# A change to a kernel

A Trainium2 kernel in raw Bass. Each change is traced through the code before it is run; then its result is given, and at the end why.

## The inputs

From the reference program:

~~~python
D_MODEL = 1024
BATCH = 1
SEQ = 1024
DEPTH = 1
DEC_BATCH = 8
DEC_SEQ = 1
PAST_LEN = 8192
PAGE_SIZE = 128
N_META = 16
MIX_WIDTH = D_MODEL
CONV_CH = MIX_WIDTH // 2
CONV_WIDTH = 3
RET_HEADS = 4
QK_DIM = (MIX_WIDTH // 2) // RET_HEADS
V_DIM = (MIX_WIDTH // 2) // RET_HEADS
RET_WIDTH = RET_HEADS * V_DIM
CHUNK = 128
D_FF = 4 * D_MODEL
ROPE_BASE = 10000.0
EPS = 1e-6
IN_WIDTHS = (CONV_CH, CONV_CH, CONV_CH, RET_HEADS * QK_DIM, RET_HEADS * QK_DIM, RET_WIDTH, RET_WIDTH)
IN_TOTAL = sum(IN_WIDTHS)
SPLITS = tuple(int(s) for s in np.cumsum(IN_WIDTHS)[:-1])
kernel_name = "hymba_conv_retention_decode_step"
_drawn_inputs = setup_inputs
def setup_inputs(seed: int = 0) -> dict:
    key = jax.random.key(seed)
    ks = jax.random.split(key, 16)
    f32 = jnp.float32
    return {
        "x_prompt": jax.random.normal(ks[0], (BATCH, SEQ, D_MODEL), f32),
        "x_sample": jax.random.normal(ks[1], (DEC_BATCH, DEC_SEQ, D_MODEL), f32),
        "cache_conv": jax.random.normal(ks[2], (DEPTH, DEC_BATCH, CONV_WIDTH - 1, CONV_CH), f32),
        "state_ret": 0.5 * jax.random.normal(ks[3], (DEPTH, DEC_BATCH, RET_HEADS, QK_DIM, V_DIM), f32),
        "meta_tokens": jax.random.normal(ks[4], (N_META, D_MODEL), f32),
        "norm_mix": 1.0 + 0.02 * jax.random.normal(ks[5], (DEPTH, D_MODEL), f32),
        "w_in": jax.random.normal(ks[6], (DEPTH, D_MODEL, IN_TOTAL), f32) * D_MODEL ** -0.5,
        "conv_w": jax.random.normal(ks[7], (DEPTH, CONV_WIDTH, CONV_CH), f32) * CONV_WIDTH ** -0.5,
        "w_out": jax.random.normal(ks[8], (DEPTH, MIX_WIDTH, D_MODEL), f32) * MIX_WIDTH ** -0.5,
        "norm_mlp": 1.0 + 0.02 * jax.random.normal(ks[9], (DEPTH, D_MODEL), f32),
        "w_up": jax.random.normal(ks[10], (DEPTH, D_MODEL, D_FF), f32) * D_MODEL ** -0.5,
        "w_down": jax.random.normal(ks[11], (DEPTH, D_FF, D_MODEL), f32) * D_FF ** -0.5,
        "norm_final": 1.0 + 0.02 * jax.random.normal(ks[12], (D_MODEL,), f32),
    }
def setup_inputs(seed=0):
    import zlib
    import numpy as np
    out = dict(_drawn_inputs(seed))
    spreads = {}
    factors = {'norm_mlp': 3.573, 'norm_final': 2.859}
    for name, (base, spread) in spreads.items():
        noise = np.random.default_rng([zlib.crc32(name.encode()), seed]).standard_normal(out[name].shape)
        drawn = base * np.exp(spread * noise) if base else spread * noise
        out[name] = __import__('jax').numpy.asarray(drawn.astype(out[name].dtype))
    for name, factor in factors.items():
        out[name] = (out[name] * factor).astype(out[name].dtype)
    return out
~~~

## The kernel

This version passes the check below. Parts that the changes do not touch are left out, as marked.

~~~python
from contextlib import ExitStack
import concourse.bass as bass
import numpy as np
from concourse import mybir
from concourse.alu_op_type import AluOpType as ALU
F32 = mybir.dt.float32
F32R = mybir.dt.float32r
ACT = mybir.ActivationFunctionType
P = 128
D = 1024
META = 16
SEQ = 1024
# ... lines 13 to 40 left out
HALF = (COLS - META) // 2
TQ = HALF // 2
SEQ_OUT = [(n, l) for n in range(KT) for l in ((0, 1) if n < 4 else (1, 0))]
GROUPS = len(SEQ_OUT)
A_OP = ((0, 0), 1, (0, 1), 2, 0, (1, 1), 3)
BANK = (0, 1, 0, 1, 2, 1, 2)
STARTS = (True, True, False, False, True, False, False)
UNITS = DFF // P // 2
LASTU = UNITS - 1
BLOCKS = 8
DN = [(b, n, (0, 1)) for b in range(BLOCKS) for n in range(4 if b < BLOCKS - 1 else 1)] + [(BLOCKS - 1, n, (t,)) for t in range(2) for n in range(1, 4)]
ND = len(DN)
NW = 4 * BLOCKS
FINAL_AT = {(NW, 3): 0, (NW + 1, 0): 1, (NW + 1, 5): 2, (NW + 2, 3): 3}
NORM_AT = {(NW + 1, 1): 0, (NW + 1, 3): 1, (NW + 2, 1): 2, (NW + 2, 6): 3}
def dn_slot(wi):
    return wi - NW + 4 if wi >= NW - 2 else 1 if wi > 4 and wi % 2 else 0
ACC = [[(4, 1), (5, 1), (6, 1), (7, 1)], [(0, 1), (7, 0), (1, 1), (2, 1)], [(0, 0), (3, 1), (1, 0), (2, 0)], [(3, 0), (4, 0), (5, 0), (6, 0)]]
OF_STEP = (None, 1, 0, 3, 3, 2, 1)
FIRST_AT = (2, 3, 4, 6)
# ... lines 61 to 68 stand in the diff
def unit_cols(n, t):
    return wide(t) if n < 2 else wide(t, CONV0) if n < 4 else narrow(t)
def narrow(t):
# ... lines 72 to 80 stand in the diff
    return half - 15 if 15 <= half <= 15 + XT else None
def tok(i):
    return P * i, min(P * i + P, COLS)
def program(nc, io):
    ctx = ExitStack()
    with ctx:
        place = [16512]
        def at(name, shape, dt, offset):
            return nc.alloc_sbuf_tensor_at(name, [P, *shape], dt, offset=offset)
        def region(size):
            here = place[0]
            place[0] = here + -(-size // 32) * 32
            assert place[0] <= 229344, place[0]
            return here
        def sem(name):
            return ctx.enter_context(nc.semaphore(name))
        W4 = 4 * COLS
        a = region(2 * KT * W4)
        x_hi = at("x_hi", [KT, COLS], F32R, a)
# ... lines 100 to 175 left out
        std_row = [at("std_row0", [2, TQ], F32, o2 + 12288), at("std_row1", [2, TQ], F32, O_END)]
# ... lines 177 to 181 left out
        a1 = at("a1", [4, HALF], F32, o2)
# ... lines 183 to 213 left out
        pair = [ctx.enter_context(nc.psum_tensor(f"pair{i}", [P, 2, 512], F32)) for i in range(4)]
        bank = [pair[i // 2][:, i % 2, :] for i in range(8)]
        MAIN = bank[0:3]
        O_B, SC_B, KT_B, S_B, SMP_B = bank[3:8]
        XT_B = [(bank[3], bank[4]), (bank[5], bank[6])]
        x_in = [sem(f"x_in{i}") for i in range(3)]
        raw_in = [sem(f"raw_in{i}") for i in range(4)]
        ident_in, prm_in, tab_in, rope_in = sem("ident_in"), sem("prm_in"), sem("tab_in"), sem("rope_in")
        vs_out, state_in, vbc_in, gain_in = sem("vs_out"), sem("state_in"), sem("vbc_in"), sem("gain_in")
        state_out, S_out, conv_out = sem("state_out"), sem("S_out"), sem("conv_out")
        y_stored = [sem(f"y_stored{i}") for i in range(4)]
        const_set, prm_t, prm_ready = sem("const_set"), sem("prm_t"), sem("prm_ready")
        xT_done, xhi_done, xlo_done = sem("xT_done"), sem("xhi_done"), sem("xlo_done")
        ssqx_done, stdx_done, rstdx_done, diag_done = sem("ssqx_done"), sem("stdx_done"), sem("rstdx_done"), sem("diag_done")
        rope_ready = sem("rope_ready")
        w_gained, w_high, w_ready = sem("w_gained"), sem("w_high"), sem("w_ready")
        main_done, main_read = sem("main_done"), sem("main_read")
        rot_added, q_ready, u_ready, gate_ready = sem("rot_added"), sem("q_ready"), sem("u_ready"), sem("gate_ready")
        conv_done = sem("conv_done")
        score_done, masked, ktok_ready = sem("score_done"), sem("masked"), sem("ktok_ready")
        o_done, o_read, Sinc_done, S_ready = sem("o_done"), sem("o_read"), sem("Sinc_done"), sem("S_ready")
        std_ready, o_normed, yT_done, y_ready = sem("std_ready"), sem("o_normed"), sem("yT_done"), sem("y_ready")
        ksmp_ready, state_dec, state_new = sem("ksmp_ready"), sem("state_dec"), sem("state_new")
        smp_done, smp_read, qsmp_set, qsmp_ready = sem("smp_done"), sem("smp_read"), sem("qsmp_set"), sem("qsmp_ready")
        silu_done, vtail_ready = sem("silu_done"), sem("vtail_ready")
        yhi_done, ylo_done = sem("yhi_done"), sem("ylo_done")
        ctail_done, ctailT_done, crows_ready = sem("ctail_done"), sem("ctailT_done"), sem("crows_ready")
        xs_done, h_done, hsq_done, ssq_done = sem("xs_done"), sem("h_done"), sem("hsq_done"), sem("ssq_done")
        sum_done, std2_done, r_moved, rstd2_done, r_in = sem("sum_done"), sem("std2_done"), sem("r_moved"), sem("rstd2_done"), sem("r_in")
        one_done, t1_done, t2_done, t3_done, t4_done = sem("one_done"), sem("t1_done"), sem("t2_done"), sem("t3_done"), sem("t4_done")
        op_high, op_low = [sem(f"op_high{i}") for i in range(7)], [sem(f"op_low{i}") for i in range(7)]
        h_saved = [sem(f"h_saved{n}") for n in range(KT)]
        up_in, up_sums, up_high, up_ready = [sem("up_in0"), sem("up_in1")], sem("up_sums"), sem("up_high"), sem("up_ready")
        up_done, s1_done, x_copied, up_read = sem("up_done"), sem("s1_done"), sem("x_copied"), sem("up_read")
        up_scaled, mid_set, mid_sums = sem("up_scaled"), sem("mid_set"), sem("mid_sums")
# ... lines 249 to 255 stand in the diff
            "fT_done", "fsq_done", "fstd_done", "frstd_done", "f_ready"))
        dve_own, passed = sem("dve_own"), sem("passed")
        def stores(passes, parity):
            return 16 * ((passes + 1 - parity) // 2)
        def wait_alone(engine, semaphore, value):
            engine.wait_ge(semaphore, value)
            engine.sem_inc(passed, 1)
        w_in_t = io["w_in"][0].rearrange("(k p) n -> p k n", p=P)
        w_out_t = io["w_out"][0].rearrange("(k p) n -> p k n", p=P)
        w_up_t = io["w_up"][0].rearrange("(k p) n -> p k n", p=P)
        w_down_t = io["w_down"][0].rearrange("(k p) n -> p k n", p=P)
        xp, xs, meta = io["x_prompt"][0], io["x_sample"], io["meta_tokens"]
        IN_TILES = [K0, Q0, U0, C0, G0, B0]
        K_ORDER = [k for k in range(KT) if k != HEADS - 1] + [HEADS - 1]
        def raw_loaded_in(h, n):
            return 16 * (2 + n // 3) + 32 * h
        def half_bank(i):
            return bank[BANK[i]]
        def out_pair(gi):
            return pair[gi % 3 if gi < 12 else 3 if gi == 12 else (gi - 1) % 3]
        def final_bank(i):
            return pair[(3, 2, 3, 2, 3, 2, 1, 0, 3)[i]]
# ... lines 278 to 284 left out
        def _(sp):
            def load_x(i):
# ... lines 287 to 293 left out
                elif i == XT - 1:
# ... lines 295 to 375 left out
            def load_mid(m):
# ... lines 377 to 384 left out
                if b == 0:
                    sp.wait_ge(up_done, 7 * LASTU + j // 2 + 1)
                elif b == 1:
                    sp.wait_ge(up_done, 7 * UNITS)
                else:
                    sp.wait_ge(dn_done, 28 * (b - 1))
                sp.dma_start(m_raw[b % 2][j][:, :, :], m_dram[2 * b:2 * b + 2, :, j, :].rearrange("u p c -> p u c")).then_inc(mid_in[j], 16)
            def load_h(n, i):
                which = (1, 0, 3, 2)[i]
                f, l = n + 4 * (which // 2), which % 2
                if n:
                    sp.wait_ge(dn_read, 7 * (n - 1) + FIRST_AT[i])
# ... lines 397 to 399 left out
            for q in range(LASTU):
# ... lines 401 to 406 left out
                if q == LASTU - 1:
                    sp.wait_ge(up_ready, 7 * LASTU)
# ... lines 409 to 413 left out
            store_row(LASTU, 0)
# ... lines 415 to 418 left out
            store_row(LASTU, 6)
            store_row(LASTU, 2)
# ... lines 421 to 426 left out
            for wi in range(NW):
                b, n = wi // 4, wi % 4
                if wi + 2 < NW:
# ... lines 430 to 434 left out
                if b < BLOCKS - 1:
                    for j in ((2,), (3, 4), (5, 6), ())[n] if b == 0 else ((0, 1, 2), (3, 4), (5, 6), ())[n]:
                        load_mid(7 * (b + 1) + j)
                if wi == 1:
                    store_sums(LASTU)
            sp.wait_ge(dn_done, 7 * (NW - 4))
# ... lines 441 to 458 left out
        def _(pool):
# ... lines 460 to 474 left out
            def head(h, last):
                for n in range(INUNITS):
                    if n + 2 < INUNITS:
                        gain((n + 2) % 3, raw_loaded_in(h, n + 2), GMIX)
                    elif not last:
                        gain((n + 2) % 3, raw_loaded_in(h + 1, n + 2 - INUNITS), GMIX)
                    if n < 2:
                        for t in range(NT):
                            pool.wait_ge(main_read, G_HEAD * h + (G_IN + NT * n + t + 1))
                            a0, a1 = wide(t)
                            s = (NT * n + t) % 2
                            dst = (k_rot, q_rot)[n]
                            g.tensor_tensor(dst[:, a0:a1], rot1[:, s, 0:a1 - a0], rot2[:, s, 0:a1 - a0], ALU.add).then_inc(rot_added, 1)
# ... lines 488 to 496 left out
                    if n == 2:
                        for t in range(NT):
                            pool.wait_ge(main_read, G_HEAD * h + (G_IN + NT * n + t + 1))
                            a0, a1 = unit_cols(n, t)
                            g.tensor_tensor(u_n[:, a0:a1], u_n[:, a0:a1], rstd_b[:, a0:a1], ALU.mult).then_inc(u_ready, 1)
# ... lines 502 to 510 left out
            def up_sum(u, i):
# ... lines 512 to 526 left out
                elif i == 1:
                    pool.wait_ge(up_sums, 4 * u + 1)
                    g.tensor_tensor(sums[1][:, :], sums[0][:, :], a11, ALU.subtract).then_inc(up_sums, 1)
                elif i == 2:
# ... lines 531 to 562 left out
            def down_low(wi, i):
                n = dn_slot(wi)
                src = dn_raw[wi % 2][:, 2 * A_OP[i][0] + A_OP[i][1], :, :] if i in (0, 2, 5) else dn_s[A_OP[i]][:, :, :]
                pool.wait_ge(dn_high, 7 * wi + i + 1)
                g.tensor_tensor(dn_lo[n][i][:, :, :], src, dn_hi[n][i][:, :, :], ALU.subtract).then_inc(dn_ready, 1)
            for wi in range(NW):
# ... lines 569 to 571 left out
            def close(q):
                b, n, ts = DN[q]
                c0, c1 = TQ * ts[0], TQ * (ts[-1] + 1)
                for which, seen in ((2, 1), (1, 2), (3, 5)):
                    pool.wait_ge(dn_read, 7 * q + (seen if q >= NW else 7))
                    c = acc(n, which)[:, c0:c1]
                    g.tensor_tensor(c, c, a1[:, n, c0:c1], ALU.add).then_inc(closed, 1)
# ... lines 579 to 582 left out
            for q in range(NW - 4, ND):
                close(q)
                if q == NW:
                    pool.wait_ge(closed, 3)
                    gather(0)
                if q >= NW:
                    pool.wait_ge(dn_read, 7 * q + 7)
                    pool.wait_ge(closed, 3 * (q - NW + 5))
                    gather(DN[q][1])
        @block.scalar
        def _(act):
            s = nc.scalar
            def high(slot, dst_slot, used, dst=w_hi):
                if used is not None:
                    act.wait_ge(main_done, used)
                s.activation(dst[:, dst_slot, :], w_raw[:, slot, :], ACT.Copy).then_inc(w_high, 1)
            act.sem_inc(state_out, 16)
            act.sem_inc(S_out, 16)
            def x_high(i):
                c0, c1 = tok(i)
                for hf in range(2):
                    act.wait_ge(xT_done, 2 * i + hf + 1)
                    src = XT_B[i % 2][hf][:, :].rearrange("p (k c) -> p k c", c=P)[:, :, 0:c1 - c0]
                    s.activation(x_hi[:, 4 * hf:4 * hf + 4, c0:c1], src, ACT.Copy).then_inc(xhi_done, 1)
            for i in range(XT):
# ... lines 608 to 610 left out
                if i == 0:
                    act.wait_ge(prm_t, 1)
                    s.activation(prm[:, :], SMP_B[:, 0:PROWS], ACT.Copy).then_inc(prm_ready, 1)
                    act.wait_ge(prm_ready, 1)
                    for u in range(U_IN):
                        act.wait_ge(raw_in[u], 16)
                        for k in (2 * u, 2 * u + 1):
                            ins = s.activation(wv_hi[:, k, :], unit(u, 2)[:, k % 2, :], ACT.Copy, scale=prm[:, GMIX + k:GMIX + k + 1])
# ... lines 619 to 630 left out
            def retention(h, step):
                if step:
# ... lines 633 to 635 left out
                    s.activation(o_tok[0:rows, c, :], O_B[0:rows, 0:P], ACT.Copy)
                    s.activation(O_B[0:rows, P:2 * P], O_B[0:rows, 0:P], ACT.Square, accum_out=ms_o[0:rows, c:c + 1]).then_inc(o_read, 1)
                    act.wait_ge(o_read, 9 * h + c + 1)
                if step < XT:
# ... lines 640 to 643 left out
                    s.activation(k_tok[0:rows, c % 2, :], KT_B[0:rows, 0:P], ACT.Copy,
                                 scale=hsc[0:rows, bass.ds(h, 1), kd:kd + 1].rearrange("p a b -> p (a b)")).then_inc(ktok_ready, 1)
            def y_high(parts, l):
                c0, c1 = cols(l)
                for k0, k1 in parts:
                    ins = s.activation(y_hi[:, k0:k1, l, :], y_raw[:, k0:k1, c0:c1], ACT.Copy)
                ins.then_inc(yhi_done, 1)
            def head(h, last):
                for n in range(INUNITS):
# ... lines 653 to 657 left out
                    for t in range(NT):
# ... lines 659 to 661 left out
                        if j == 4:
                            act.wait_ge(rot_added, 6 * h + 3)
                            s.activation(k_smp, k_rot[:, PROMPT:COLS], ACT.Copy, scale=SCALE).then_inc(ksmp_ready, 1)
                            s.activation(v_tail[0:TAIL, :].unsqueeze(1), v[0:TAIL, XT - 1:XT, bass.ds(h * P, P)], ACT.Copy).then_inc(vtail_ready, 1)
                        if j == 5:
                            wait_alone(act, state_in, 16 * h + 16)
                            s.activation(state[:, :, :], state[:, :, :], ACT.Copy,
                                         scale=hsc[:, bass.ds(h, 1), GAM:GAM + 1].rearrange("p a b -> p (a b)")).then_inc(state_dec, 1)
                        if j == 6:
                            act.wait_ge(rot_added, 6 * h + 6)
                            act.wait_ge(qsmp_set, 1)
                            s.activation(q_smp[:, :, :].rearrange("p a b -> p (a b)")[:, 0:SAMPLES * SAMPLES:SAMPLES + 1],
                                         q_rot[:, PROMPT:COLS], ACT.Copy).then_inc(qsmp_ready, 1)
# ... lines 675 to 679 left out
                        if j == 12:
                            act.wait_ge(smp_done, h + 1)
                            s.activation(o_smp[0:SAMPLES, :], SMP_B[0:SAMPLES, 0:P], ACT.Copy)
# ... lines 683 to 689 left out
                        if n == 4:
                            a0, a1 = narrow(t)
                            wait_alone(act, main_read, G_HEAD * h + (G_IN + j + 1))
                            yg = y_raw[:, bass.ds(4 + h, 1), a0:a1]
# ... lines 694 to 707 left out
            s.activation(c_rows[0:2 + SAMPLES, :], SMP_B[0:2 + SAMPLES, :], ACT.Copy).then_inc(crows_ready, 1)
# ... lines 709 to 719 left out
            def first_block(k):
                if k:
                    act.wait_ge(t1_done, k)
                s.activation(b_one[:, :], hid_half(k, 0), ACT.Copy, scale=gain_at(k)).then_inc(one_done, 1)
            def op_split(i, k):
# ... lines 725 to 731 left out
                src = hid_half(n, 1 if i in (1, 4, 6) else 0)
                if i in (1, 4):
                    s.activation(b_hi[i][:, k, :], src, ACT.Copy).then_inc(op_high[i], 1)
                else:
                    s.activation(b_hi[i][:, k, :], src, ACT.Copy, scale=gain_at(n)).then_inc(op_high[i], 1)
            def block_split(i):
# ... lines 738 to 740 left out
                s.activation(b_hi[i][:, :, :], hid[:, n0:n0 + 4, META:META + HALF], ACT.Copy).then_inc(op_high[i], 1)
            def std_rows(t):
# ... lines 743 to 745 left out
                s.activation(std_row[t][0:1, :, :], pair[3][0:1, :, 0:TQ], ACT.Sqrt, scale=1.0 / D, bias=eps[0:1, :]).then_inc(std2_done, 1)
# ... lines 747 to 751 left out
            def up_split(u, i):
# ... lines 753 to 760 left out
                s.activation(up_hi[i][:, :, :], up_source(u, i), ACT.Copy).then_inc(up_high, 1)
# ... lines 762 to 778 left out
            def down_split(wi, i):
                n = dn_slot(wi)
                if wi == 0:
                    act.wait_ge(up_done, 7 * LASTU + i // 2 + 1)
                elif wi < 5:
                    act.wait_ge(dn_done, 7 * (wi - 1) + i + 1)
                elif wi == 5:
                    act.wait_ge(dn_read, 7 * 4)
                elif n < 2:
                    act.wait_ge(dn_done, 7 * (wi - 2) + i + 1)
                else:
                    act.wait_ge(dn_done, 7 * (NW - 4))
                if i in (0, 2, 5):
                    act.wait_ge(dn_in[wi % 2], 64 * (wi // 2 + 1))
                    src = dn_raw[wi % 2][:, 2 * A_OP[i][0] + A_OP[i][1], :, :]
                else:
                    act.wait_ge(dn_sums, 4 * wi + A_OP[i] + 1)
                    src = dn_s[A_OP[i]][:, :, :]
                s.activation(dn_hi[n][i][:, :, :], src, ACT.Copy).then_inc(dn_high, 1)
            def mid_split(m):
                b, j = m // 7, m % 7
                act.wait_ge(mid_in[j], 16 * (b + 1))
                s.activation(m_hi[b % 2][j][:, :, :], m_raw[b % 2][j][:, :, :], ACT.Copy).then_inc(mid_high, 1)
            def squared(q, which):
                act.wait_ge(up_scaled, 4 * q + which + 1)
                x = (hid_half(0, 0), hid_half(6, 0), hid_half(2, 0), hid_half(3, 1))[which]
# ... lines 805 to 811 stand in the diff
                        if q > 1:
                            squared(q - 1, 3)
                        if q:
                            act.wait_ge(up_read, 5 * q - 1)
                        else:
                            act.wait_ge(t4_done, 1)
                        act.wait_ge(up_done, 7 * q + 1)
                        s.activation(hid_half(0, 1).rearrange("p (t c) -> p t c", c=TQ), pair[0][:, :, 0:TQ], ACT.Copy).then_inc(s1_done, 1)
                        if q == 1:
                            squared(0, 2)
                            squared(0, 3)
                    if q == 0 and i < 2:
                        std_rows(i)
                    if q == 0 and i == 2:
                        act.wait_ge(up_done, 3)
                        act.wait_ge(op_low[3], 1)
                        s.activation(hid_half(0, 0).rearrange("p (t c) -> p t c", c=TQ), pair[0][:, :, 0:TQ], ACT.Copy).then_inc(x_copied, 1)
                    if q and i == 2:
                        squared(q, 0)
                    if q < LASTU:
                        for u, j in SPLITS.get((q, i), ((q + 1, i),)):
                            up_split(u, j)
                    else:
                        if i:
                            mid_split(i - 1)
# ... lines 837 to 843 stand in the diff
                        block_split(3 + 2 * i)
                    if q == 0 and i == 2:
                        for k in range(4):
# ... lines 847 to 865 stand in the diff
                s.activation(sq_f[0:rows, :, :], final_bank(i)[0:rows, :, :], ACT.Square, accum_out=ssq_f[0:rows, i % 2:i % 2 + 1]).then_inc(fsq_done, 1)
                act.wait_ge(fsq_done, i + 1)
                if i >= 2:
                    act.wait_ge(frstd_done, i - 1)
                s.activation(std_f[0:rows, i % 2:i % 2 + 1], ssq_f[0:rows, i % 2:i % 2 + 1], ACT.Sqrt, scale=1.0 / D, bias=eps[0:rows, :]).then_inc(fstd_done, 1)
        @block.vector
        def _(dve):
            d = nc.vector
            def low(slot, dst_slot, high_count, lo=w_lo, hi=w_hi):
                dve.wait_ge(w_high, high_count)
                d.tensor_tensor(lo[:, dst_slot, :], w_raw[:, slot, :], hi[:, dst_slot, :], ALU.subtract).then_inc(w_ready, 1)
            dve.sem_inc(y_ready, 3)
            d.memset(eps, EPS).then_inc(const_set, 1)
            d.memset(ones[:, :], 1.0).then_inc(const_set, 1)
            def read_v(i):
                rows = tok(i)[1] - tok(i)[0]
                gi = max(2 * i - 1, 0)
                dve.wait_ge(main_done, gi + 1)
                d.tensor_scalar(v[0:rows, i, :], MAIN[gi % 3][0:rows, :], rstd_x[0:rows, i:i + 1], None, ALU.mult).then_inc(main_read, 1)
# ... lines 885 to 896 left out
            def x_low(i):
                c0, c1 = tok(i)
                for hf in range(2):
                    dve.wait_ge(xhi_done, 2 * i + hf + 1)
                    src = XT_B[i % 2][hf][:, :].rearrange("p (k c) -> p k c", c=P)[:, :, 0:c1 - c0]
                    d.tensor_tensor(x_lo[:, 4 * hf:4 * hf + 4, c0:c1], src, x_hi[:, 4 * hf:4 * hf + 4, c0:c1], ALU.subtract).then_inc(xlo_done, 1)
# ... lines 903 to 951 left out
            def head(h, last):
# ... lines 953 to 958 left out
                for n in range(INUNITS):
                    for t in range(NT):
# ... lines 961 to 964 left out
                        a0, a1 = unit_cols(n, t)
                        w = a1 - a0
# ... lines 967 to 987 left out
                        if n < 2:
# ... lines 989 to 991 left out
                            d.tensor_tensor(rot1[:, sl, 0:w], pb[:, 0:w], cosr[:, a0:a1], ALU.mult)
                            d.tensor_tensor(rot2[0:64, sl, 0:w], pb[64:128, 0:w], sinr[64:128, a0:a1], ALU.mult)
                            d.tensor_tensor(rot2[64:128, sl, 0:w], pb[0:64, 0:w], sinr[0:64, a0:a1], ALU.mult).then_inc(main_read, 1)
                        elif n == 2:
                            d.tensor_tensor(u_n[:, a0:a1], pb[:, 0:w], rstd_b[:, a0:a1], ALU.mult).then_inc(main_read, 1)
                        elif n == 3:
                            dve.wait_ge(u_ready, 3 * h + t + 1)
                            d.tensor_tensor(cu[:, a0:a1], pb[:, 0:w], u_n[:, a0:a1], ALU.mult).then_inc(main_read, 1)
                        elif n == 4:
                            d.tensor_tensor(y_raw[:, bass.ds(4 + h, 1), a0:a1], pb[:, 0:TW].unsqueeze(1), rstd_b[:, a0:a1].unsqueeze(1), ALU.mult).then_inc(main_read, 1)
                        else:
                            if t == 0:
                                dve.wait_ge(gate_ready, h + 1)
                            yb = y_raw[:, bass.ds(h, 1), a0:a1]
# ... lines 1006 to 1042 left out
            def halves(x):
                return x.rearrange("p (t c) -> p t c", c=TQ)
            def out_read(gi):
# ... lines 1046 to 1049 left out
                d.tensor_tensor(hc, out_pair(gi)[:, :, 0:TQ], hc, ALU.add).then_inc(h_done, 1)
# ... lines 1051 to 1056 left out
            def combine(j, k):
# ... lines 1058 to 1063 left out
                elif j == 2:
# ... lines 1065 to 1068 left out
                elif j == 3:
# ... lines 1070 to 1078 left out
            def op_rest(i, k):
                n = k + 4 if i in (2, 6) else k
                dve.wait_ge(op_high[i], k + 1)
                src = hid_half(n, 1 if i in (1, 4, 6) else 0)
                if i in (1, 4):
                    if i == 4:
                        dve.wait_ge(conv_out, 48)
                    d.tensor_tensor(b_lo[i][:, k, :], src, b_hi[i][:, k, :], ALU.subtract).then_inc(op_low[i], 1)
                else:
                    d.scalar_tensor_tensor(out=b_lo[i][:, k, :], in0=src, scalar=gain_at(n), in1=b_hi[i][:, k, :], op0=ALU.mult, op1=ALU.subtract).then_inc(op_low[i], 1)
# ... lines 1089 to 1092 left out
            def up_low(u, i):
                dve.wait_ge(up_high, 7 * u + i + 1)
                if i in (0, 2, 5):
                    r, c = A_OP[i]
                    src = up_raw[u % 2][:, r, 4 * c:4 * c + 4, :]
                else:
                    src = (up_s if u else up_s0)[A_OP[i]][:, :].rearrange("p (k n) -> p k n", n=P)
                d.tensor_tensor(up_lo[i][:, :, :], src, up_hi[i][:, :, :], ALU.subtract).then_inc(up_ready, 1)
# ... lines 1101 to 1126 left out
            def mid_low(m, half):
                b, j = m // 7, m % 7
                dve.wait_ge(mid_high, m + 1)
                d.tensor_tensor(m_lo[b % 2][j][:, half, :], m_raw[b % 2][j][:, half, :], m_hi[b % 2][j][:, half, :], ALU.subtract).then_inc(mid_ready, 1)
            def split(x):
                return x.rearrange("p (t c) -> p t c", c=TQ)
# ... lines 1133 to 1135 left out
            def scaled(q, which):
                x = (b11, b22, b21, b12)[which]
                src = pair[0][:, :, 0:TQ] if q and which == 0 else x
                if which:
                    dve.wait_ge(up_read, 5 * q + which + 2)
                if q == 0:
                    if which == 0:
                        dve.wait_ge(x_copied, 1)
                    dve.wait_ge(r_in, 16)
                d.scalar_tensor_tensor(out=x, in0=src, scalar=0.0, in1=r_cols[which % 2], op0=ALU.max, op1=ALU.mult).then_inc(up_scaled, 1)
            def mid_sum(q, i):
                c11, t2, c21, t3, t1, t4, c22 = (hid_half(j, 0) for j in range(7))
                c12 = hid_half(3, 1)
                if i == 0:
                    dve.wait_ge(mid_set, 4 * q + 4)
                    if q:
                        dve.wait_ge(rest_saved[(q - 1) % 2], 32 * ((q - 1) // 2 + 1))
                    d.tensor_tensor(t1, c12, c11, ALU.subtract).then_inc(mid_sums, 1)
                elif i == 1:
                    dve.wait_ge(mid_sums, 4 * q + 1)
                    d.tensor_tensor(t2, c22, t1, ALU.subtract).then_inc(mid_sums, 1)
                elif i == 2:
                    d.tensor_tensor(t3, c22, c12, ALU.subtract).then_inc(mid_sums, 1)
                else:
# ... lines 1160 to 1166 stand in the diff
                    if i == 0 and q > 1:
                        for j in range(4):
                            mid_sum(q - 1, j)
                    if i == 1:
                        dve.wait_ge(up_done, 7 * q + 2)
                        dve.wait_ge(s1_done, q + 1)
                        d.tensor_tensor(u2, yb, s1, ALU.add).then_inc(up_read, 1)
                    if i == 2 and q:
                        dve.wait_ge(up_done, 7 * q + 3)
                        dve.wait_ge(first_saved[(q - 1) % 2], 16 * ((q - 1) // 2 + 1))
                        scaled(q, 0)
                    if i == 3:
                        dve.wait_ge(up_done, 7 * q + 4)
                        d.tensor_tensor(u3, yb, s1, ALU.add).then_inc(up_read, 1)
                    if i == 4:
                        dve.wait_ge(up_done, 7 * q + 5)
                        dve.wait_ge(up_read, 5 * q + 2)
                        if q:
                            dve.wait_ge(c22_saved[(q - 1) % 2], 16 * ((q - 1) // 2 + 1))
                        else:
                            dve.wait_ge(op_low[5], 1)
                        d.tensor_tensor(b22, zb, u3, ALU.add).then_inc(up_read, 1)
                    if i == 5:
                        dve.wait_ge(up_done, 7 * q + 6)
                        if q:
                            dve.wait_ge(c21_saved[(q - 1) % 2], 16 * ((q - 1) // 2 + 1))
                        d.tensor_tensor(b21, yb, s1, ALU.add).then_inc(up_read, 1)
                    if i == 6:
                        dve.wait_ge(up_done, 7 * q + 7)
                        d.tensor_tensor(b12, zb, u2, ALU.add).then_inc(up_read, 1)
                    if q == 0 and i == 1:
                        block_rest(3)
# ... lines 1199 to 1211 stand in the diff
                        for k in range(4):
                            op_rest(6, k)
                        dve.wait_ge(r_moved, 48)
                        d.reciprocal(std_col[0:86, :], std_col[0:86, :]).then_inc(rstd2_done, 1)
                    if q and i >= 4 and (q, i) != (LASTU, 6):
                        scaled(q, i - 3)
                    if q == 0 and i == 5:
                        scaled(0, 0)
                        scaled(0, 1)
                    if q == 0 and i == 6:
                        scaled(0, 2)
                        scaled(0, 3)
            def split(x):
                return x.rearrange("p (t c) -> p t c", c=TQ)
            def final_norm(i):
                rows = final_rows(i)
                dve.wait_ge(fstd_done, i + 1)
                d.reciprocal(rstd_f[0:rows, i % 2:i % 2 + 1], std_f[0:rows, i % 2:i % 2 + 1]).then_inc(frstd_done, 1)
                dve.wait_ge(frstd_done, i + 1)
# ... lines 1231 to 1235 left out
                                       scalar=rstd_f[0:rows, i % 2:i % 2 + 1], in1=gain_f[0:rows, :].rearrange("p (h c) -> p h c", h=2),
                                       op0=ALU.mult, op1=ALU.mult).then_inc(f_ready, 1)
            for q, (b, n, ts) in enumerate(DN):
                c0, c1 = TQ * ts[0], TQ * (ts[-1] + 1)
                for i in range(7):
                    src = half_bank(i)[:, 0:TQ].unsqueeze(1) if len(ts) == 1 else pair[BANK[i]][:, :, 0:TQ]
                    dve.wait_ge(dn_done, 7 * q + i + 1)
                    if (b, n) == (0, 2):
                        if i == 1:
                            dve.wait_ge(mid_sums, 4 * UNITS)
                        if i == 2:
                            dve.wait_ge(first_saved[LASTU % 2], stores(UNITS, LASTU % 2))
                        if i == 3:
                            dve.wait_ge(c21_saved[LASTU % 2], stores(UNITS, LASTU % 2))
                        if i == 5:
                            dve.wait_ge(rest_saved[LASTU % 2], 2 * stores(UNITS, LASTU % 2))
                            dve.wait_ge(c22_saved[LASTU % 2], stores(UNITS, LASTU % 2))
                    if i == 0:
                        to = split(a1[:, n, c0:c1])
# ... lines 1255 to 1261 stand in the diff
                        d.tensor_tensor(to, src, split(h_in[:, k, :]), ALU.add).then_inc(dn_read, 1)
                    else:
                        if i == 4:
                            dve.wait_ge(dn_read, 7 * q + 4)
# ... lines 1266 to 1282 stand in the diff
                final_norm(i)
        @block.tensor
        def _(pe):
            m_ = nc.tensor
            def three(out, pairs, waits=None, middle=None):
                for i, (sh, sl, mh, ml) in enumerate(pairs):
                    if waits and i in waits:
                        pe.wait_ge(*waits[i])
                    m_.matmul(out, sh, mh, start=i == 0, stop=False)
                    m_.matmul(out, sh, ml, start=False, stop=False)
                    ins = m_.matmul(out, sl, mh, start=False, stop=i == len(pairs) - 1)
                    if middle and i == len(pairs) // 2 - 1:
                        middle()
                return ins
            def transposes(i):
                c0, c1 = tok(i)
                rows = c1 - c0
                pe.wait_ge(x_in[i % 3], 16 * (i // 3 + 1) + 16 * (i % 3 == 0) + 16 * (i == XT - 1))
                if i >= 2:
# ... lines 1302 to 1347 left out
            def w_pairs(slot, src_hi, src_lo, a0, a1, order=range(KT), width=P, n0=0, hi=w_hi, lo=w_lo):
                return [(hi[:, slot, width * k + n0:width * k + n0 + P], lo[:, slot, width * k + n0:width * k + n0 + P],
                         src_hi[:, k, a0:a1], src_lo[:, k, a0:a1]) for k in order]
# ... lines 1351 to 1378 left out
            def head(h, last):
                for n in range(INUNITS):
                    pe.wait_ge(w_ready, INUNITS * h + (U_IN + n + 1))
                    for t in range(NT):
                        j = NT * n + t
                        a0, a1 = unit_cols(n, t)
# ... lines 1385 to 1389 left out
                        three(MAIN[t][:, 0:a1 - a0], w_pairs(n % 2, x_hi, x_lo, a0, a1), middle=middle).then_inc(main_done, 1)
# ... lines 1391 to 1416 left out
            def out_group(gi):
# ... lines 1418 to 1430 left out
                for t in range(2):
                    for idx, k in enumerate(K_ORDER):
# ... lines 1433 to 1435 left out
                        mh, ml = y_hi[:, k, l, TQ * t:TQ * t + TQ], y_lo[:, k, c0 + TQ * t:c0 + TQ * t + TQ]
                        to = out_pair(gi)[:, t, 0:TQ]
                        m_.matmul(to, sh, mh, start=idx == 0, stop=False)
                        m_.matmul(to, sh, ml, start=False, stop=False)
                        ins = m_.matmul(to, sl, mh, start=False, stop=idx == KT - 1)
                ins.then_inc(main_done, 1)
            def row_sums(t):
# ... lines 1443 to 1446 left out
                for l in range(2):
                    ins = m_.matmul(pair[3][:, l, 0:TQ], ones[:, :], ssq_h[:, l, TQ * t:TQ * t + TQ], start=True, stop=True)
# ... lines 1449 to 1451 left out
            def product(to, shs, sls, mhs, mls, i):
                last = len(mhs) - 1
                more = not STARTS[i]
                for k in range(len(mhs)):
                    m_.matmul(to, shs[k], mhs[k], start=STARTS[i] and k == 0, stop=False, skip_group_check=more)
                    m_.matmul(to, shs[k], mls[k], start=False, stop=False, skip_group_check=more)
                    ins = m_.matmul(to, sls[k], mhs[k], start=False, stop=k == last, skip_group_check=more)
                return ins
            for q in range(UNITS):
                for i in range(7):
                    pe.wait_ge(up_ready, 7 * q + i + 1)
                    if i == 0:
                        if q == 0:
                            pe.wait_ge(h_done, GROUPS - 2)
                        elif q == 1:
# ... lines 1467 to 1469 left out
                    elif i == 2:
                        pe.wait_ge(s1_done, q + 1)
                    elif i in (1, 4) and q:
                        pe.wait_ge(up_read, 5 * q - (1 if i == 1 else 0))
                    elif i == 3:
                        pe.wait_ge(up_read, 5 * q + 1)
                    elif i >= 5:
# ... lines 1477 to 1483 left out
                    for t in range(2):
                        ins = product(pair[BANK[i]][:, t, 0:TQ], [up_hi[i][:, k, :] for k in range(4)], [up_lo[i][:, k, :] for k in range(4)],
                                      [b_hi[i][:, k, TQ * t:TQ * t + TQ] for k in range(4)], [b_lo[i][:, k, TQ * t:TQ * t + TQ] for k in range(4)], i)
# ... lines 1487 to 1489 left out
            def final_transposes(i):
                l, c0, c1 = FINAL[i]
                pe.wait_ge(closed, 12 if i < 4 else 21)
                if i == 4:
                    pe.wait_ge(dn_read, 7 * ND)
                if i in (2, 3, 4, 5):
                    pe.wait_ge(f_ready, i - 1)
                elif i == 8:
                    pe.wait_ge(f_ready, 5)
                if i == REST:
                    pe.wait_ge(gathered, 16)
                for f in range(KT):
                    src = rest_f[:, f, :] if l is None else acc(f % 4, 2 * (f // 4) + l)[:, c0:c1]
                    ins = m_.transpose(final_bank(i)[0:final_rows(i), f // 4, P * (f % 4):P * (f % 4) + P], src, ident[:, :])
                ins.then_inc(fT_done, 1)
            for q, (b, n, ts) in enumerate(DN):
                wi = q if q < NW else q - 3
                for i in range(7):
                    pe.wait_ge(dn_ready, 7 * wi + i + 1)
                    pe.wait_ge(mid_ready, 14 * b + 2 * i + 2)
                    if i == 0:
                        if q:
                            pe.wait_ge(dn_read, 7 * q - 4)
                        else:
                            pe.wait_ge(up_scaled, 4 * LASTU + 1)
                    elif i in (1, 4):
                        if q:
# ... lines 1517 to 1524 stand in the diff
                    for t in ts:
                        ins = product(half_bank(i)[:, 0:TQ] if len(ts) == 1 else pair[BANK[i]][:, t, 0:TQ], [dn_hi[wn][i][:, k, :] for k in range(2)], [dn_lo[wn][i][:, k, :] for k in range(2)],
                                      [m_hi[b % 2][i][:, k, TQ * t:TQ * t + TQ] for k in range(2)], [m_lo[b % 2][i][:, k, TQ * t:TQ * t + TQ] for k in range(2)], i)
                    ins.then_inc(dn_done, 1)
                    if (q, i) in FINAL_AT:
                        final_transposes(FINAL_AT[(q, i)])
            for i in range(4, len(FINAL)):
                final_transposes(i)
def tables():
    f = np.float32
    inv = (f(1) / np.power(f(10000), np.arange(0, DK, 2, dtype=f) / f(DK))).astype(f)
    pos = np.concatenate([np.arange(PROMPT, dtype=f), np.full(SAMPLES, PAST, f)])
    ang = (pos[None, :] * inv[:, None]).astype(f)
    cos, sin = np.cos(ang).astype(f), np.sin(ang).astype(f)
    gamma = np.exp(np.log(f(1) - f(2) ** (f(-5) - np.arange(HEADS, dtype=f))).astype(f)).astype(np.float64)
    i = np.arange(P)
    mask_t = np.zeros((P, HEADS, P))
    dec_t = np.zeros((P, HEADS, P))
    hsc_t = np.zeros((P, HEADS, 8))
# ... lines 1544 to 1586 left out
~~~

## The check

Each version is built for the chip and then run in the instruction-level simulator with its race detector on. The run must end, and the outputs must be finite and agree with the reference within bounds. A version can fail by a data race, a semaphore race, a deadlock, NaN or inf, wrong values, a read of memory that it has not written, or a refusal by the build. The simulator fills memory that was never written with NaN and refuses most reads of bytes that still belong to an earlier tile.

## Change 1, to the kernel above

~~~diff
--- before.py
+++ after.py
@@ -61,8 +61,10 @@
 def cols(half):
     c0 = META + HALF * half
     return c0, c0 + HALF
-def mid_step(n):
-    return {0: {4: 0}, 1: {1: 1, 4: 2}, 2: {1: 3, 4: 4}, 3: {1: 5, 4: 6}}[n]
+def mid_step(b, n):
+    if b == 0:
+        return ({}, {4: 0}, {0: 1, 2: 2, 4: 3}, {0: 4, 2: 5, 4: 6})[n]
+    return ({4: 0}, {1: 1, 4: 2}, {1: 3, 4: 4}, {1: 5, 4: 6})[n]
 def wide(t, first=0):
     return (first, START[0] + TW) if t == 0 else (START[t], START[t] + TW)
 CONV0 = META - 2
@@ -72,9 +74,9 @@
     return START[t], START[t] + TW
 WARM = (7, 12)
 AHEAD = {}
-for _wi in range(5, 10):
+for _wi in range(5, NW):
     for _i in range(7):
-        AHEAD.setdefault(min(28 + (28 * (_wi - 5) + 4 * _i) // 5 + 1, 55), []).append((_wi, _i))
+        AHEAD.setdefault(max(30 + 62 * (_wi - 5) // 10 + 55 * _i // 100, 7 * (_wi - 2) + _i), []).append((_wi, _i))
 FINAL = [(l, c, c + P) for l in range(2) for c in (0, P)] + [(0, 256, 384), (None, 496, HALF), (0, 384, 496), (1, 256, 384), (1, 384, 496)]
 REST = 5
 def chunk_step(half):
@@ -249,7 +251,7 @@
         first_saved, rest_saved = [sem(f"first_saved{i}") for i in range(2)], [sem(f"rest_saved{i}") for i in range(2)]
         c22_saved, c21_saved = [sem(f"c22_saved{i}") for i in range(2)], [sem(f"c21_saved{i}") for i in range(2)]
         dn_in, dn_sums, dn_high, dn_ready = [sem("dn_in0"), sem("dn_in1")], sem("dn_sums"), sem("dn_high"), sem("dn_ready")
-        dn_done, dn_read = sem("dn_done"), sem("dn_read")
+        dn_done, dn_read, a1_copied = sem("dn_done"), sem("dn_read"), sem("a1_copied")
         mid_in, mid_high, mid_ready = [sem(f"mid_in{j}") for j in range(7)], sem("mid_high"), sem("mid_ready")
         h_back, closed, gathered = [sem(f"h_back{i}") for i in range(4)], sem("closed"), sem("gathered")
         fT_done, fsq_done, fstd_done, frstd_done, f_ready = (sem(n) for n in (
@@ -805,7 +807,8 @@
                 s.activation(x, x, ACT.Square).then_inc(mid_set, 1)
             up_split(0, 2)
             SPLITS = {(0, 0): ((0, 3),), (0, 1): ((0, 4),), (0, 2): ((0, 5),), (0, 3): ((0, 6),), (0, 4): ((1, 0),), (0, 5): ((1, 1), (1, 2), (1, 3)),
-                      (0, 6): (), (1, 0): ((1, 4), (1, 5)), (1, 1): ((1, 6), (2, 0)), (1, 2): ((2, 1),), (1, 3): ((2, 2),), (1, 4): ((2, 3), (2, 4))}
+                      (0, 6): ((1, 4), (1, 5), (1, 6)), (1, 0): (), (1, 1): ((2, 0),), (1, 2): (), (1, 3): (), (1, 4): ((2, 1), (2, 2)), (1, 5): ((2, 3), (2, 4)),
+                      (1, 6): ((2, 5), (2, 6))}
             for q in range(UNITS):
                 for i in range(7):
                     if i == 0:
@@ -837,7 +840,7 @@
                         down_split(0, i)
                     if q and i in (4, 5):
                         squared(q, i - 3)
-                    if q == 0 and i == 5:
+                    if q == 0 and i == 6:
                         squared(0, 0)
                         squared(0, 1)
                     if q == 0 and i < 2:
@@ -847,19 +850,20 @@
                             op_split(6, k)
             for q, (b, n, ts) in enumerate(DN):
                 for i in range(7):
-                    if b < BLOCKS - 1 and i in mid_step(n):
-                        mid_split(7 * (b + 1) + mid_step(n)[i])
+                    if b < BLOCKS - 1 and i in mid_step(b, n):
+                        mid_split(7 * (b + 1) + mid_step(b, n)[i])
+                    if q == 0 and i == 0:
+                        mid_split(6)
+                    if b == 0 and i == 0:
+                        act.wait_ge(dn_done, 7 * q + 1)
+                        s.activation(a1[:, n, :].rearrange("p (t c) -> p t c", c=TQ), pair[BANK[0]][:, :, 0:TQ], ACT.Copy).then_inc(a1_copied, 1)
                     if q < 4:
                         down_split(q + 1, i)
-                    elif q < 8:
+                    else:
                         for wi, j in AHEAD.get(7 * q + i, ()):
                             down_split(wi, j)
-                    elif q + 2 < NW:
-                        down_split(q + 2, i)
-                    if q == 0 and i == 3:
+                    if q == 0 and i == 5:
                         squared(LASTU, 3)
-                    if q == 0 and i == 0:
-                        mid_split(6)
             for i in range(len(FINAL)):
                 rows = final_rows(i)
                 act.wait_ge(fT_done, i + 1)
@@ -1160,7 +1164,8 @@
                     dve.wait_ge(mid_sums, 4 * q + 2)
                     d.tensor_tensor(t4, c21, t2, ALU.subtract).then_inc(mid_sums, 1)
             LOWS = {(0, 0): (), (0, 1): ((0, 4),), (0, 2): (), (0, 3): (), (0, 4): ((0, 6),), (0, 5): ((1, 0), (1, 1)), (0, 6): ((1, 2), (1, 3)),
-                    (1, 0): ((1, 4), (1, 5)), (1, 1): ((1, 6), (2, 0)), (1, 2): ((2, 1),), (1, 3): ((2, 2),), (1, 4): ((2, 3), (2, 4))}
+                    (1, 0): (), (1, 1): ((1, 4), (1, 5)), (1, 2): ((1, 6), (2, 0)), (1, 3): (), (1, 4): ((2, 1), (2, 2)), (1, 5): ((2, 3), (2, 4)),
+                    (1, 6): ((2, 5), (2, 6))}
             for q in range(UNITS):
                 yb, zb = pair[1][:, :, 0:TQ], pair[2][:, :, 0:TQ]
                 for i in range(7):
@@ -1199,13 +1204,13 @@
                     if q == 0 and i == 2:
                         block_rest(5)
                         up_low(0, 5)
-                    if q == 1 and i < 3:
-                        for j in ((0, 1), (2,), (3,))[i]:
-                            mid_sum(0, j)
                     if q < LASTU:
                         for u, j in LOWS.get((q, i), ((q + 1, i),)):
                             up_low(u, j)
-                    elif i >= 2:
+                    if q == 1 and i in (1, 2):
+                        mid_sum(0, 2 * i - 2)
+                        mid_sum(0, 2 * i - 1)
+                    if q == LASTU and i >= 2:
                         mid_low(i - 2, 0)
                         mid_low(i - 2, 1)
                     if q == 0 and i == 3:
@@ -1255,7 +1260,8 @@
                     else:
                         to = split(acc(n, OF_STEP[i])[:, c0:c1])
                     if i == 0 and b == 0:
-                        d.tensor_copy(to, src).then_inc(dn_read, 1)
+                        dve.wait_ge(a1_copied, q + 1)
+                        dve.sem_inc(dn_read, 1)
                     elif b == 0 and i in (1, 2, 3, 5):
                         k = (1, 2, 3, 5).index(i)
                         dve.wait_ge(h_back[k], 16 * n + 16)
@@ -1266,17 +1272,16 @@
                         if q >= NW and i >= 5:
                             dve.wait_ge(closed, 3 * (q - NW + 4) + i - 4)
                         d.tensor_tensor(to, src, to, ALU.add).then_inc(dn_read, 1)
-                    if q == 0 and i < 2:
-                        mid_low(5 + i, 0)
-                        mid_low(5 + i, 1)
-                    if q == 0 and i == 2:
+                    if q == 0 and i < 4:
+                        mid_low(5 + i // 2, i % 2)
+                    if q == 0 and i == 4:
                         scaled(LASTU, 3)
                     if q == 1 and i < 4:
                         mid_sum(LASTU, i)
                     if b < BLOCKS - 1:
                         for back in (1, 2):
-                            if i - back in mid_step(n):
-                                mid_low(7 * (b + 1) + mid_step(n)[i - back], back - 1)
+                            if i - back in mid_step(b, n):
+                                mid_low(7 * (b + 1) + mid_step(b, n)[i - back], back - 1)
                     if (q, i) in NORM_AT:
                         final_norm(NORM_AT[(q, i)])
             for i in range(4, len(FINAL)):
@@ -1517,8 +1522,8 @@
                             pe.wait_ge(dn_read, 7 * q - (1 if i == 1 else 0))
                         else:
                             pe.wait_ge(up_read, 5 * UNITS - (1 if i == 1 else 0))
-                    elif i < 4:
-                        pe.wait_ge(dn_read, 7 * q + i - 1)
+                    elif i == 2 and b == 0:
+                        pe.wait_ge(a1_copied, q + 1)
                     else:
                         pe.wait_ge(dn_read, 7 * q + i - 1)
                     wn = dn_slot(wi)
~~~

### Trace

1. Hunks, in order.
- `mid_step(b, n)`: block 0 gets its own table, keys {}, {4:0}, {0:1,2:2,4:3}, {0:4,2:5,4:6}.
- `AHEAD`: now covers wi 5..31, with new step numbers.
- New semaphore `a1_copied`.
- ACT `SPLITS`: units 1 and 2 re-spread. `squared(0,0)` and `squared(0,1)` move from (0,5) to (0,6).
- ACT down loop: `mid_split(6)` comes first at (0,0); ACT copies pair[0] into `a1` in block 0; wi >= 5 goes through AHEAD; `squared(LASTU,3)` moves from i=3 to i=5.
- DVE `LOWS`: re-spread; `mid_sum(0,*)` moves to (1,1) and (1,2), after the lows.
- DVE down loop: the a1 copy becomes a wait plus `sem_inc(dn_read)`; `mid_low(5..6)` is spread over i=0..3; `scaled(LASTU,3)` moves to i=4.
- PE: product i=2 in block 0 waits on `a1_copied`.

2. Are the splits still in counter order? ACT runs (0,3)...(0,6), (1,0), (1,1..3), (1,4..6), nothing at (1,0), (2,0), (2,1..2), (2,3..4), (2,5..6), then unit 3 by default at q=2. DVE lows run (0,4), (0,6), (1,0..1), (1,2..3), (1,4..5), (1,6)+(2,0), (2,1..2), (2,3..4), (2,5..6). None is missing or doubled; (0,3) and (0,5) are issued elsewhere, the latter by `up_low(0, 5)`.

3. Can the later lows starve PE? PE (1,i) needs `up_ready` 8+i. DVE at (1,1) waits `up_done` 9, which needs lows (1,0) and (1,1), issued at (0,5). DVE (1,2) and (1,3) need (1,2) and (1,3), issued at (0,6). DVE (1,4) and (1,5) need the lows issued at (1,1), and (1,6) needs the one issued at (1,2). For unit 2, low (2,0) at DVE (1,2) needs the split at ACT (1,1), which follows ACT (1,0). That step needs `up_read` 4, `up_done` 8 and `up_scaled` 4, the last from DVE (0,6). No cycle shows. The SP load order and the body of `up_split` are left out.

4. Does the moved `mid_sum(0,*)` meet an overwrite? `mid_sum(0,0)` reads c12 and c11 at (1,1). `scaled(1,0)` overwrites c11 at (1,2), later on DVE, and after `first_saved`. Sums 2 and 3 read c22, c12, c21 and t2. c22 is rewritten at (1,4), c21 at (1,5) and c12 at (1,6), all later. The `mid_set` wait of 4 is met by ACT (1,0). The definition of `u2` is left out, but sums 2 and 3 already followed its write. `first_saved` must not sit behind store_sums on SP; that order is left out too.

5. Squares: `squared(0,0)` and `squared(0,1)` still precede 2 and 3, so `mid_set` keeps its order. `squared(LASTU,3)` at ACT (0,5) waits for `scaled(LASTU,3)` at DVE (0,4). DVE needs only `dn_done` 5 there, so nothing circular arises.

6. AHEAD by hand: wi=5 gives 30,30,31,31,32,32,33. wi=6 gives 36..39, wi=7 42..45, wi=10 61..64. wi=14 starts at 85 and ends at 84+6=90. wi=16 gives 98..104, and wi=31 203..209. Steps rise strictly between units, so `dn_high` stays in order. PE q=5 starts at step 35 with wi=5 already split. Slot reuse: wi=6 waits `dn_done` 7*4+i+1, covering wi=4 in slot 0.
Could a mid_split block ACT before a needed down_split? At step 32 `mid_split(14)` needs a load behind `dn_done` 28, which needs wi <= 3, split in q <= 2. For b=2 it stands at step 60, after wi=7 and wi=8. That closes.

7. Mid tables: block 0 issues m=7 at (1,4), m=8,9,10 at q=2 and m=11,12,13 at q=3. DVE lows follow at +1 and +2: keys 0,2,4 give 1,2 / 3,4 / 5,6. All 28 `mid_ready` are reached by (3,6), before PE (4,6). In q=0, lows m=5 at i=0,1 make 12 for PE (0,5), and m=6 at i=2,3 makes 14 for PE (0,6). `mid_split(6)` precedes the ACT copy.

8. a1: ACT waits `dn_done` 7q+1 and copies [P,2,258] from pair[0], fp32, legal on ACT, into `a1[:, n, :]`, 516 wide. PE (q,2) accumulates into pair[0] again only after `a1_copied` q+1. PE (q+1,0) needs `dn_read` 7q+3, so the DVE read of i=2 has landed. DVE reads a1 at q=4 after `a1_copied` 4, and Pool later still. Does another tile at `o2` have a late DVE reader? `std_row0` begins at o2+12288 while a1 ends at 8256. Other tiles there are left out; the old write was also gated by `dn_done` 1.

9. Is `dve.sem_inc(dn_read, 1)` ordered after earlier dn_read increments? At (1,0) it is preceded by DVE op (0,6), whose `then_inc` is the seventh. The waits in front are `dn_done` 8, from a PE product that needed only `dn_read` 3 (and 5 at (0,6)), and `a1_copied` 2, which needs `dn_done` 8. Neither implies 6 or 7. The Trainium skill's PSUM page says the sequencer waits for dispatch and not completion, so on silicon a sequencer increment could overtake ops 5 and 6. PE (1,1) waits for 6 to reuse pair[1]. This is a real weakness. Yet all dn_read increments come from one engine's program, and PE's 12 matmuls of 258 columns usually separate them. Whether the race detector treats a same-engine `sem_inc` as unordered is not shown; the printed lines do not settle it.

10. Cycle check at (1,0): DVE waits for ACT's copy; ACT has behind it `down_split(1,6)` (`dn_done` 7) and `squared(LASTU,3)` (DVE (0,4)). PE (1,0) needs the slot-0 low for wi=1, i=0. All of these precede.

11. Weighing: counters, slots and waits of the rescheduling close. The riskiest new access is ACT's a1 copy against PE's next product in pair[0], closed by `pe.wait_ge(a1_copied, q + 1)`. The remaining doubt is the bare `sem_inc` on dn_read, which would surface as a semaphore race if judged unordered. The forecast is a pass.

Verdict before the run: it passes the check (chance of passing: 64 in 100).

### Result

The version failed with a semaphore race.

~~~text
SemaphoreRace: DVE (I-6087) increments semaphore 230:dn_read from 7 to 8 and is not ordered after SP (I-728)'s wait for it >= 6, which can be met by DVE (I-6082) (incremented it to 6) and also by this update: on hardware the wait may pass after either.
~~~

## Trying a fix

Step 9 found this. I-6087 is the bare `dve.sem_inc(dn_read, 1)` at q=1, taking 7 to 8; I-6082 made 6; SP's wait for 6 is `load_h(1, 3)`. Waiting for `7 * q` first orders the update after every counted one; q=2 and q=3 share the slip.

~~~diff
--- before.py
+++ after.py
@@ -1262,4 +1262,6 @@
                     if i == 0 and b == 0:
                         dve.wait_ge(a1_copied, q + 1)
+                        if q:
+                            dve.wait_ge(dn_read, 7 * q)
                         dve.sem_inc(dn_read, 1)
                     elif b == 0 and i in (1, 2, 3, 5):
~~~

At q=1, 2 and 3 the increment now follows a wait for all 7, 14 or 21 earlier ones, so neither SP's nor PE's lower waits can race with it. Those increments belong to DVE operations already issued, whose needs do not include this update, so no cycle arises. The totals stay the same. The remaining risk is a later fault that the first one hid, in left-out loads or in the new AHEAD steps. Chance of passing: 83 in 100.

The patched version passed the check.

The run confirms that the added wait removes the race, and no second failure appeared behind it; the patched version was not run on a chip. It is a cure that keeps the ACT copy. It gives up the overlap in which DVE's sequencer passed this point with its adds unfinished. No run tested `q=2` and `q=3` alone. The try's "is `load_h(1, 3)`" wants a "likely": the calls of `load_h` are left out.

## Why change 1 failed

An increment that a `>=` wait does not count is safe if ordered after the wait or after the increments that it counts; this one is ordered after neither. The Trainium skill's PSUM page says a sequencer increment follows dispatch, not completion. Before the change it hung on `d.tensor_copy`. On a chip SP could likely refill the `h_in` part that the i=5 add still reads, and PE could reuse pair[1]; the timing needed is not run.

The trace in hindsight. Step 9 found the right line and the right counts: DVE's waits imply `dn_read` 5, "Neither implies 6 or 7". It then set this aside because "all dn_read increments come from one engine's program" and because PE's matmuls "usually separate them". The first is not an order between a sequencer increment and engine completions. The second is timing, and a race needs only a permitted order.

Step 9 also named only PE's wait. It did not visit `sp.wait_ge(dn_read, 7 * (n - 1) + FIRST_AT[i])` in `load_h`.

Step 11 then called the doubt unsettled and forecast a pass, with `pe.wait_ge(a1_copied, q + 1)` as the riskiest point. That wait does order the ACT copy, but it says nothing about the DVE adds at i=5 and i=6. The rest of the schedule, AHEAD and the `mid_ready` counts included, passed the check unchanged in the patched version.

To carry over. When an engine instruction's `then_inc` is replaced by a bare `sem_inc` on a semaphore that the same engine also raises by completion, list every engine's waits on values that the earlier increments should reach, and check for each that the bare increment is ordered after that wait or after the increments that it counts. Waits in front of it that prove every earlier increment has landed are enough.
